# A change to a kernel

A Trainium2 kernel in Tile. Each change is traced through the code before it is run; then its result is given, and at the end why.

## The inputs

From the reference program:

~~~python
D_MODEL = 2048
BATCH = 1
SEQ = 256
DEPTH = 1
GLA_HEADS = 4
GLA_DK = (D_MODEL // 2) // GLA_HEADS
GLA_DV = D_MODEL // GLA_HEADS
GLA_GATE_RANK = 16
GLA_GATE_NORMALIZER = 16.0
GLA_CHUNK = 64
MLA_HEADS = 16
MLA_Q_RANK = D_MODEL // 4
MLA_KV_RANK = 512
MLA_NOPE = 128
MLA_ROPE = 64
MLA_V = 128
ROPE_THETA = 10000.0
Q_BLOCK = 128
FFN_HIDDEN = ((8 * D_MODEL // 3 + 255) // 256) * 256
NORM_EPS = 1e-6
N_MOD = 6
IN_WIDTHS = (GLA_HEADS * GLA_DK, GLA_HEADS * GLA_DK, GLA_HEADS * GLA_DV, GLA_HEADS * GLA_DV,
             GLA_GATE_RANK, MLA_Q_RANK, MLA_KV_RANK, MLA_ROPE, D_MODEL, D_MODEL)
IN_TOTAL = sum(IN_WIDTHS)
DEPTH_2 = 2
HEAD_DIM = 128
RET_HEADS = 6
RET_W = RET_HEADS * HEAD_DIM
RET_CHUNK = 128
DIFF_HEADS = 4
DIFF_QK = HEAD_DIM // 2
DIFF_W = DIFF_HEADS * HEAD_DIM
LRU_W = 768
LRU_BLOCKS = 8
LRU_BW = LRU_W // LRU_BLOCKS
CONV_W = 4
LRU_C = 8.0
D_MIX = RET_W + DIFF_W + LRU_W
D_IN = sum(SPLIT_SIZES)
EPS = 1e-6
_drawn_inputs = setup_inputs
def setup_inputs(seed=0):
    out = dict(first_inputs(seed))
    for name, value in second_inputs(seed + 1).items():
        if name != "x":
            out[name + "_2"] = value
    return out
def setup_inputs(seed=0):
    import zlib
    import numpy as np
    out = dict(_drawn_inputs(seed))
    spreads = {}
    factors = {'norm_mix_g': 5.543,
     'gla_onorm_g': 8.0,
     'mla_q_norm_g': 8.0,
     'mla_kv_norm_g': 8.0,
     'norm_ffn_g': 4.69,
     'lru_ba_2': 49.81,
     'lru_bx_2': 25.188}
    for name, (base, spread) in spreads.items():
        noise = np.random.default_rng([zlib.crc32(name.encode()), seed]).standard_normal(out[name].shape)
        drawn = base * np.exp(spread * noise) if base else spread * noise
        out[name] = __import__('jax').numpy.asarray(drawn.astype(out[name].dtype))
    for name, factor in factors.items():
        out[name] = (out[name] * factor).astype(out[name].dtype)
    return out
~~~

## The kernel

This version passes the check below. Parts that the changes do not touch are left out, as marked.

~~~python
import math
from contextlib import ExitStack
import numpy as np
import concourse.bass as bass
import concourse.tile as tile
from concourse import mybir
from concourse._compat import with_exitstack
F32 = mybir.dt.float32
F32R = mybir.dt.float32r
I32 = mybir.dt.int32
AF = mybir.ActivationFunctionType
ALU = mybir.AluOpType
AX = mybir.AxisListType
PSUM = bass.MemoryType.PSUM
P = 128
S = 256
D = 2048
KT = D // P
NT = S // P
EPS = 1e-6
FFN = 5632
O_Q, O_K, O_V, O_G, O_LAT, O_GA, O_GB = 0, 1024, 2048, 4096, 6144, 7248, 9296
N_LAT = 1104
L_GK, L_CQ, L_CKV, L_KR = 0, 16, 528, 1040
# ... lines 25 to 30 stand in the diff
    ident = np.eye(P, dtype=f)
    i = np.arange(P)
    cmask = np.where(i[None, :] <= i[:, None], 0.0, -1e30).astype(f)
    tri = ((i[:, None] <= i[None, :]) & (i[:, None] // 64 == i[None, :] // 64)).astype(f) / f(16.0)
    jj, ii = i[:, None], i[None, :]
    masks = [((ii // 128 == jj // 128) & (ii // 64 == 1) & (jj // 64 == 0))]
    for g in LEVELS:
        masks.append((ii // (2 * g) == jj // (2 * g)) & (ii // g % 2 == 1) & (jj // g % 2 == 0))
    masks.append(ii == jj)
# ... lines 40 to 45 left out
    rel = (np.arange(S)[None, :] - i[:, None]).astype(np.float64)
    dec = np.where(rel >= 0, np.exp(np.maximum(rel, 0)[None] * lg[:, None, None]), 0.0) * 128.0 ** -0.5
    dec = np.ascontiguousarray(dec.astype(f).transpose(1, 0, 2))
    return {"c_ident": ident, "c_cmask": cmask, "c_tri": tri, "c_gmask": np.ascontiguousarray(gmask),
            "c_inv": inv, "c_decay": dec}
@with_exitstack
def tile_two_blocks(ctx: ExitStack, tc: tile.TileContext, I: dict, out: bass.AP, stop=None):
    nc = tc.nc
    vec, act, pe = nc.vector, nc.scalar, nc.tensor
    pool = lambda name, bufs=1, **k: tc.tile_pool(name=name, bufs=bufs, **k)
# ... lines 56 to 63 stand in the diff
    px = ctx.enter_context(pool("px", 2, space=PSUM))
    def const(name, shape, src):
        t = cp.tile(shape, F32, name=name)
        nc.sync.dma_start(t, src)
        return t
    ident = const("ident", [P, P], I["c_ident"])
    x_in = I["x"][0]
    X = cp.tile([P, NT, D], F32, name="X")
    cs = ExitStack()
    stp = cs.enter_context(pool("stp"))
    stg = stp.tile([P, P], F32, name="stg")
    rows = lambda ap: ap.rearrange("(r p) -> r p", p=P)
    nc.sync.dma_start(stg[0:16], rows(I["c"][0]))
    nc.sync.dma_start(stg[16:32], rows(I["norm_mix_g"][0]))
    nc.sync.dma_start(stg[32:128], rows(I["ada_b"][0]))
    for t in range(NT):
        nc.sync.dma_start(X[:, t], x_in[t * P:(t + 1) * P, :])
    stg2 = stp.tile([64, P], F32, name="stg2")
    nc.sync.dma_start(stg2[0:16], rows(I["norm_ffn_g"][0]))
    for l in range(2):
        nc.sync.dma_start(stg2[16 + 16 * l:32 + 16 * l], rows(I["pre_norm_g_2"][l]))
    nc.sync.dma_start(stg2[48:52], rows(I["mla_q_norm_g"][0]))
    nc.sync.dma_start(stg2[52:56], rows(I["mla_kv_norm_g"][0]))
    nc.sync.dma_start(stg2[56:58], I["diff_subln_g_2"])
    nc.sync.dma_start(stg2[58:62], rows(I["gla_onorm_g"][0]))
    nc.sync.dma_start(stg2[62:64], I["diff_subln_g_2"])
    cmask = const("cmask", [P, P], I["c_cmask"])
    ones = cp.tile([P, P], F32, name="ones")
    vec.memset(ones, 1.0)
    def ptile(pool_, shape, tag):
        return pool_.tile(shape, F32, tag=tag, name=tag)
    def transpose_cols(src, n, w, name):
        ps = ptile(pt, [P, 4, P], "tp")
        pe.transpose(ps[0:w, 0, 0:n], src, ident[0:n, 0:n])
        t = cp.tile([w, n], F32, name=name)
# ... lines 99 to 102 left out
    cs.close()
    cT = cp.tile([P, KT], F32, name="cT")
    act.activation(cT, vc[:, 0:16], AF.Silu)
    g_mix, ada_bT = vc[:, 16:32], vc[:, 32:128]
    g_ffn = vc2[:, 0:16]
# ... lines 108 to 110 left out
    def rstd(ss, n, count, name):
        v = sm.tile([P, n], F32, tag="rs_v" + str(n), name="rs_v")
        y = sm.tile([P, n], F32, tag=name, name=name)
        w = sm.tile([P, n], F32, tag="rs_w" + str(n), name="rs_w")
        vec.tensor_scalar(v, ss, 1.0 / count, EPS, ALU.mult, ALU.add)
        vec.tensor_scalar(y.bitcast(I32), v.bitcast(I32), -0.5, 1597463007.0, ALU.mult, ALU.add)
        for _ in range(3):
            if n == 1:
                vec.tensor_scalar(w, y, y, v, ALU.mult, ALU.mult)
# ... lines 120 to 122 left out
            vec.tensor_scalar(w, w, -0.5, 0.5, ALU.mult, ALU.add)
            if n == 1:
                vec.scalar_tensor_tensor(y, y, w, y, ALU.mult, ALU.add)
# ... lines 126 to 129 left out
    def sumsq(src, dst):
        n = src.shape[-1]
        junk = ev.tile([P, 512], F32, tag="junk", name="junk", bufs=1)
        act.activation(junk[:, 0:n], src, AF.Square, accum_out=dst)
    def row_rstd(ssc, name):
        s = sm.tile([P, 1], F32, tag="ssum", name="ssum")
        vec.reduce_sum(s, ssc, axis=AX.X)
        return rstd(s, 1, D, name)
# ... lines 138 to 157 stand in the diff
            gb = blocks[g0:g0 + group]
            W = [wblock(w, r0, nk, n0, nw) for (_, r0, nk) in gb]
            for t in range(NT):
                sl = slice(t * P, (t + 1) * P)
                for bi, (k0, _, nk) in enumerate(gb):
                    H, L = W[bi]
                    for k in range(nk):
                        first = g0 + bi == 0 and k == 0
                        last = g0 + bi == nb - 1 and k == nk - 1
                        o = ps[t][:, 0:nw]
                        pe.matmul(o, AH[:, k0 + k, sl], L[:, k, 0:nw], start=first, stop=False)
                        pe.matmul(o, AH[:, k0 + k, sl], H[:, k, 0:nw], start=False, stop=False)
# ... lines 170 to 175 stand in the diff
        for q in range(n):
            pe.transpose(ps[:, q], src[:, q * P:(q + 1) * P], ident)
        sl = (slice(None), slice(k0, k0 + n), slice(t * P, (t + 1) * P))
        if gain is None:
            split(AH[sl], AL[sl], ps[:, 0:n])
            return
        tmp = ev.tile([P, 4, P], F32, tag="tT", name="tT", bufs=2)
        for q in range(n):
            if shift is None:
                act.mul(tmp[:, q], ps[:, q], gain[:, q:q + 1])
            else:
                act.activation(tmp[:, q], ps[:, q], AF.Identity, scale=gain[:, q:q + 1], bias=shift[:, q:q + 1])
        split(AH[sl], AL[sl], tmp[:, 0:n])
    def norm_to_T(src, r, A, t, gain, shift=None, width=D):
        for c in range(width // 512):
            xs = ev.tile([P, 512], F32, tag="ev", name="xs")
# ... lines 192 to 236 stand in the diff
        tl = lambda name, dt=F32: tp_.tile([P, NT, P], dt, name=name)
        pos_i = tp_.tile([P, 2, NT], I32, name="pos_i")
        pos_f = tp_.tile([P, 2, NT], F32, name="pos_f")
        nc.sync.dma_start(pos_i[:, 0], I["positions"][0].rearrange("(t p) -> p t", p=P))
        nc.sync.dma_start(pos_i[:, 1], I["positions_2"][0].rearrange("(t p) -> p t", p=P))
        inv = tp_.tile([P, P], F32, name="inv")
        nc.sync.dma_start(inv, I["c_inv"][0].partition_broadcast(P))
        vec.tensor_copy(pos_f, pos_i)
        ang = tl("ang")
        for t in range(NT):
            vec.tensor_scalar(ang[:, t, 0:32], inv[:, 0:32], pos_f[:, 0, t:t + 1], None, ALU.mult)
            vec.tensor_scalar(ang[:, t, 32:128], inv[:, 32:128], pos_f[:, 1, t:t + 1], None, ALU.mult)
        MAGIC = 1.5 * 2.0 ** 23
        TWO_PI = 2.0 * math.pi
        def parts(v, bits):
            res = []
            for b in bits:
                e = math.floor(math.log2(abs(v))) - b + 1
                p_ = float(np.float32(round(v / 2.0 ** e) * 2.0 ** e)) if b < 24 else float(np.float32(v))
                res.append(p_)
# ... lines 257 to 260 left out
        def wrap(v):
            vec.tensor_scalar(tmp, v, 1.0 / TWO_PI, MAGIC, ALU.mult, ALU.add)
            vec.tensor_scalar(tmp, tmp, MAGIC, None, ALU.subtract)
            for p_ in C2PI:
                vec.scalar_tensor_tensor(v, tmp, -p_, v, ALU.mult, ALU.add)
        def rnd(dst, src, q):
            vec.tensor_scalar(dst, src, MAGIC * q, None, ALU.add)
            vec.tensor_scalar(dst, dst, MAGIC * q, None, ALU.subtract)
        def fold(v, q):
# ... lines 270 to 273 left out
            acc = tl("fa%d" % int(math.log2(q)))
            vec.tensor_scalar(kk, kk, 1.0 / q, None, ALU.mult)
            vec.tensor_scalar(acc, kk, ca, None, ALU.mult)
            wrap(acc)
            vec.scalar_tensor_tensor(acc, kk, cb, acc, ALU.mult, ALU.add)
            return acc
# ... lines 280 to 287 left out
        vec.tensor_scalar(tmp, ang, -1.0, None, ALU.mult)
        vec.tensor_tensor(tmp, tmp, ang, ALU.max)
        vec.tensor_scalar(tmp, tmp, -1.0, math.pi / 2, ALU.mult, ALU.add)
        act.activation(trig[:, 0], tmp, AF.Sin)
    def rope(dst, src, t, c0, half, nh, tmp):
        cos = trig[:, 0, t, c0:c0 + half].unsqueeze(1)
        sin = trig[:, 1, t, c0:c0 + half].unsqueeze(1).broadcast_to([P, nh, half])
        s4 = src.rearrange("p (h c f) -> p h c f", c=2, f=half)
        d4 = dst.rearrange("p (h c f) -> p h c f", c=2, f=half)
        t4 = tmp.rearrange("p (h c f) -> p h c f", c=2, f=half)
        for c in range(2):
            vec.tensor_mul(d4[:, :, c], s4[:, :, c], cos.broadcast_to([P, nh, half]))
            vec.tensor_mul(t4[:, :, c], s4[:, :, 1 - c], sin)
# ... lines 301 to 319 stand in the diff
        cqT = (mp.tile([P, 4, S], F32R, name="cqh"), mp.tile([P, 4, S], F32R, name="cql"))
        ckT = (mp.tile([P, 4, S], F32R, name="ckh"), mp.tile([P, 4, S], F32R, name="ckl"))
        krT = mp.tile([P, S], F32, name="krT")
        gkT = cp.tile([17, S], F32, name="gkT")
        vec.memset(gkT, 1.0)
        for t in range(NT):
            for (o0, A, g, nm) in ((L_CQ, cqT, g_lq, "r_cq"), (L_CKV, ckT, g_lkv, "r_ck")):
                ss = sm.tile([P, 1], F32, tag="ss" + nm, name="ss")
                sumsq(lat[:, t, o0:o0 + 512], ss)
                norm_to_T(lat[:, t, o0:o0 + 512], rstd(ss, 1, 512, nm), A, t, g, None, 512)
            kr = ev.tile([P, 512], F32, tag="ev", name="kr")
            rope(kr[:, 0:64], lat[:, t, L_KR:L_KR + 64], t, 0, 32, 1, kr[:, 64:128])
            vec.tensor_copy(kr[:, 64:128], kr[:, 0:64])
            ps = ptile(pt, [P, 4, P], "tp")
            pe.transpose(ps[:, 0], kr[:, 0:128], ident)
            vec.tensor_copy(krT[:, t * P:(t + 1) * P], ps[:, 0])
            ps = ptile(pt, [P, 4, P], "tp")
            pe.transpose(ps[0:16, 0], lat[:, t, 0:16], ident)
            vec.tensor_copy(gkT[0:16, t * P:(t + 1) * P], ps[0:16, 0])
# ... lines 339 to 347 stand in the diff
                qr = ev.tile([P, 256], F32, tag="qr", name="qr", bufs=1)
                act.copy(q[:, 0:384], ps)
                q3 = q[:, 0:384].rearrange("p (h f) -> p h f", h=2)
                s4 = q3[:, :, 128:192].rearrange("p h (c f) -> p h c f", c=2)
                d4 = qr[:, 0:128].rearrange("p (h c f) -> p h c f", h=2, c=2)
                t4 = qr[:, 128:256].rearrange("p (h c f) -> p h c f", h=2, c=2)
# ... lines 354 to 360 left out
                pst = ptile(pt, [P, 4, P], "tp")
                pe.transpose(pst[:, 0], q[:, 0:128], ident)
                pe.transpose(pst[:, 1], q[:, 192:320], ident)
                pe.transpose(pst[:, 2], qr[:, 0:128], ident)
                act.copy(qT[:, :, t * P:(t + 1) * P], pst[:, 0:3])
            def ev_kv(t, ps):
                k = ev.tile([P, 512], F32, tag="ev", name="k")
                p4 = ps.rearrange("p (h c f) -> p h c f", h=2, c=2)
                act.copy(k[:, 0:256].rearrange("p (h f) -> p h f", h=2), p4[:, :, 0])
                act.copy(v[:, t], p4[:, :, 1])
                pst = ptile(pt, [P, 4, P], "tp")
                for hh in range(2):
                    pe.transpose(pst[:, hh], k[:, hh * P:(hh + 1) * P], ident)
                act.copy(kT[:, :, t * P:(t + 1) * P], pst[:, 0:2])
            lin(cqT, wuq, pr * 384, 384, ev_q)
            lin(ckT, wukv, pr * 512, 512, ev_kv)
            return qT, kT, v
        def mla_att(pr, qT, kT, v):
            for hh in range(2):
                ps = ptile(px, [P, 512], "px")
                r64 = slice(hh * 64, hh * 64 + 64)
                segs = ((0, 0, 128), (1, 128, 256))
                for (t, o0, nk) in segs:
                    pe.matmul(ps[:, o0:o0 + nk], qT[:, hh, t * P:(t + 1) * P], kT[:, hh, 0:nk], start=True, stop=False)
                    pe.matmul(ps[:, o0:o0 + nk], qT[r64, 2, t * P:(t + 1) * P], krT[r64, 0:nk], start=False, stop=True)
                dg = ps[:, 0:384].rearrange("p (b f) -> p b f", f=P)[:, 0:3:2]
                vec.tensor_tensor(dg, dg, cmask.unsqueeze(1).broadcast_to([P, 2, P]), ALU.add)
                mx = sm.tile([P, 2], F32, tag="mx", name="mx")
                e = ev.tile([P, 384], F32, tag="e", name="e", bufs=2)
                den = sm.tile([P, 2], F32, tag="den", name="den")
                for (t, o0, nk) in segs:
                    vec.reduce_max(mx[:, t:t + 1], ps[:, o0:o0 + nk], axis=AX.X)
                vec.tensor_scalar(mx, mx, -SC, None, ALU.mult)
                for (t, o0, nk) in segs:
                    act.activation(e[:, o0:o0 + nk], ps[:, o0:o0 + nk], AF.Exp, scale=SC, bias=mx[:, t:t + 1],
                                   accum_out=den[:, t:t + 1])
                vec.reciprocal(den, den)
                for (t, o0, nk) in segs:
                    vec.tensor_scalar(e[:, o0:o0 + nk], e[:, o0:o0 + nk], den[:, t:t + 1], None, ALU.mult)
                pst = ptile(pt, [P, 4, P], "tp")
                for b in range(3):
                    pe.transpose(pst[:, b], e[:, b * P:(b + 1) * P], ident)
                pT = ev.tile([P, 3, P], F32, tag="pT", name="pT", bufs=2)
                vec.tensor_copy(pT, pst[:, 0:3])
                po = ptile(px, [P, 512], "px")
                pe.matmul(po[:, 0:256], v[:, 0, hh], pT[:, 0:2].rearrange("p b f -> p (b f)"), start=True, stop=False)
# ... lines 407 to 412 stand in the diff
            if prev is not None:
                mla_att(pr - 1, *prev)
            prev = cur
# ... lines 416 to 430 stand in the diff
        gp = c2.enter_context(pool("glap"))
        gp2 = c2.enter_context(pool("glap2", 2))
        gmask = gp.tile([P, 8, P], F32, name="gmask")
# ... lines 434 to 442 stand in the diff
            nc.sync.dma_start(gkw[0:16], I["gla_gk_w"][0, :, hc])
            nc.sync.dma_start(gkw[16:17], I["gla_gk_b"][0:1, hc])
            for t in range(NT):
                ps = ptile(px, [P, 512], "px")
                z = ps[:, 0:256]
                pe.matmul(z, gkT[:, t * P:(t + 1) * P], gkw, start=True, stop=True)
                e = ev.tile([P, 384], F32, tag="e", name="ge", bufs=2)[:, 0:256]
                u = ev.tile([P, 512], F32, tag="ev", name="gu")
# ... lines 451 to 453 left out
                vec.tensor_scalar(b, e, 1.0, None, ALU.add)
                act.activation(a, b, AF.Ln)
                vec.scalar_tensor_tensor(b, b, -1.0, e, ALU.add, ALU.subtract)
                vec.tensor_sub(a, b, a)
                vec.scalar_tensor_tensor(la[:, t], z, 0.0, a, ALU.min, ALU.add)
            ps = ptile(px, [P, 512], "px")
            for f in range(2):
                for t in range(NT):
                    pe.matmul(ps[:, f * S + t * P:f * S + (t + 1) * P], la[:, t, f * P:(f + 1) * P], tri,
                              start=True, stop=True)
# ... lines 464 to 471 stand in the diff
                    act.copy(q[:, 0:256], ps)
                    pst = ptile(pt, [P, 4, P], "tp")
                    for f_ in range(2):
                        pe.transpose(pst[:, f_], q[:, f_ * P:(f_ + 1) * P], ident)
                    act.copy(qkT[:, 2 * j:2 * j + 2, t * P:(t + 1) * P], pst[:, 0:2])
                return f
            def ev_v(t, ps):
                act.copy(v[:, t], ps)
            lin(h, w_in, O_Q + hd * 256, 256, ev_qk(0))
            lin(h, w_in, O_K + hd * 256, 256, ev_qk(1))
            lin(h, w_in, O_V + hd * 512, 512, ev_v)
            return qkT, v
        def gla_att(hd, bT, qkT, v):
            att = gp.tile([P, 2, P], F32, tag="att", name="att")
            attx = gp.tile([P, P], F32, tag="attx", name="attx")
            q3, k3 = qkT[:, 0:2], qkT[:, 2:4]
# ... lines 488 to 490 left out
            def fold_level(g):
                d = gp2.tile([P, 2, S], F32, tag="gd", name="gd")
                qk = gp2.tile([P, 2, S], F32, tag="gqk", name="gqk")
                b0, b1 = halves(bT, g)
                d0, d1 = halves(d, g)
                n = b0.shape[1]
                last = b0[:, :, g - 1:g].broadcast_to([P, n, g])
                vec.tensor_sub(d0, last, b0)
# ... lines 499 to 504 left out
                k0, k1 = halves(k3, g)
                o0, o1 = halves(qk, g)
                vec.tensor_mul(o0, k0, d0)
# ... lines 508 to 510 left out
            for m in range(4):
                ps = ptile(px, [P, 512], "px")
                for j in range(2):
# ... lines 514 to 519 left out
                    for t in range(NT):
                        sl = slice(t * P, (t + 1) * P)
# ... lines 522 to 525 left out
                for j in range(2):
# ... lines 527 to 529 left out
                    else:
                        ms = ev.tile([P, 256], F32, tag="qr", name="ms", bufs=1)
# ... lines 532 to 534 left out
            d = gp2.tile([P, 2, S], F32, tag="gd", name="gdx")
            qk = gp2.tile([P, 2, S], F32, tag="gqk", name="gqkx")
            for f in range(2):
# ... lines 538 to 540 left out
                vec.tensor_scalar(d[:, f, 0:64], bT[:, f, 0:64], -1.0, e0, ALU.mult, ALU.add)
                vec.tensor_scalar(d[:, f, 0:64], d[:, f, 0:64], e1, None, ALU.add)
                vec.tensor_scalar(d[:, f, 64:128], bT[:, f, 64:128], -1.0, e1, ALU.mult, ALU.add)
                vec.tensor_copy(d[:, f, 128:192], bT[:, f, 128:192])
                vec.tensor_scalar(d[:, f, 192:256], bT[:, f, 192:256], e2, None, ALU.add)
            act.activation(d, d, AF.Exp)
            vec.tensor_mul(qk[:, :, 0:128], k3[:, :, 0:128], d[:, :, 0:128])
            vec.tensor_mul(qk[:, :, 128:256], q3[:, :, 128:256], d[:, :, 128:256])
            ps = ptile(px, [P, 512], "px")
# ... lines 550 to 556 stand in the diff
                    pe.matmul(ps, attx, v[:, 0], start=True, stop=False)
                pe.matmul(ps, att[:, t], v[:, t], start=t == 0, stop=True)
                ss = sm.tile([P, 1], F32, tag="ssgo%d" % t, name="ss")
                act.copy(o[:, t], ps)
                sumsq(ps, ss)
                r = rstd(ss, 1, 512, "r_go%d" % t)
                vec.tensor_scalar(o[:, t], o[:, t], r, None, ALU.mult)
            return o
        def gla_out(hd, o):
            def ev_g(t, ps):
                s = ev.tile([P, 512], F32, tag="ev", name="gs")
# ... lines 568 to 570 left out
            lin(h, w_in, O_G + hd * 512, 512, ev_g)
        prev = None
        for hd in range(4):
            bT = gla_gate(hd)
            pj = gla_proj(hd)
            o = gla_att(hd, bT, *pj)
            gla_out(hd, o)
    if stop == "gla":
        return
# ... lines 580 to 632 stand in the diff
            a = new_T(op, "o")
            for j in range(nch):
                cn = (n0 + j) * 512
                sg = {}
                def ev_g1(t, ps):
                    s = ev.tile([P, 512], F32, tag="ev", name="fs")
                    act.activation(s, ps, AF.Silu)
                    sg[t] = s
                def ev_u1(t, ps, j=j):
                    vec.tensor_mul(sg[t], sg[t], ps)
# ... lines 643 to 650 stand in the diff
            for n in range(4):
                def ev_d(t, ps, n=n):
                    c = slice(n * 512, (n + 1) * 512)
                    s = ev.tile([P, 512], F32, tag="ev", name="dg")
                    vec.tensor_mul(s, ps, gf[:, c])
                    vec.tensor_add(X[:, t, c], X[:, t, c], s)
                    if last:
                        sumsq(X[:, t, c], ssx[t][:, n:n + 1])
                blocks = [(k, (n0 * 4 + k) * P, 4) for k in range(0, nch * 4, 4)]
                lin(a, w2, n * 512, 512, ev_d, blocks)
            n0 += nch
    if stop == "ffn":
        return dump()
    c_blk.close()
    def row_bcast(pool_, name, src):
        r = pool_.tile([P, D], F32, name=name)
        nc.sync.dma_start(r, src.partition_broadcast(P))
        return r
    with ExitStack() as c2:
        rowp = c2.enter_context(pool("rowp3"))
        fg = row_bcast(rowp, "fg", I["final_norm_g"])
        ssn = [sm.tile([P, 4], F32, tag="ssn%d" % t, name="ssn") for t in range(NT)]
        for t in range(NT):
            r = row_rstd(ssx[t], "r_x%d" % t)
            for c in range(4):
                sl = slice(c * 512, (c + 1) * 512)
                vec.scalar_tensor_tensor(X[:, t, sl], X[:, t, sl], r, fg[:, sl], ALU.mult, ALU.mult)
                sumsq(X[:, t, sl], ssn[t][:, c:c + 1])
        ssx = ssn
    if stop == "final":
        return dump()
    for l in range(2):
        h = new_T(hp, "h")
        for t in range(NT):
            norm_to_T(X[:, t], row_rstd(ssx[t], "r_x%d" % t), h, t, g_pre[l])
        wi, wo = I["w_in_2"][l], I["w_out_2"][l]
        lam_init = 0.8 - 0.6 * math.exp(-0.3 * l)
        with ExitStack() as c1:
            kp = c1.enter_context(pool("kp%d" % l))
            y = kp.tile([P, NT, D], F32, name="y")
            hl, ro, do = y[:, :, 0:768], y[:, :, 768:1536], y[:, :, 1536:2048]
            sub_g = kp.tile([P, 1], F32, name="sub_g")
            vec.tensor_scalar(sub_g, vc2[:, 56 + l:57 + l], 1.0 - lam_init, None, ALU.mult)
            with ExitStack() as c2:
                up = c2.enter_context(pool("up%d" % l))
                rp = c2.enter_context(pool("rp%d" % l))
                rp2 = c2.enter_context(pool("rp2%d" % l, 2))
                st = up.tile([64, 96], F32, name="st")
                r96 = lambda ap: ap.rearrange("(r p) -> r p", p=96)
                for j in range(4):
                    nc.sync.dma_start(st[8 * j:8 * j + 8], r96(I["lru_conv_w_2"][l, j]))
                for j, nm in enumerate(("lru_conv_b_2", "lru_ba_2", "lru_bx_2", "lru_lambda_2")):
                    nc.sync.dma_start(st[32 + 8 * j:40 + 8 * j], r96(I[nm][l]))
                ps = ptile(pt, [P, 4, P], "tp")
                pe.transpose(ps[0:96, 0, 0:64], st, ident[0:64, 0:64])
# ... lines 706 to 709 left out
                vec.tensor_scalar(ls[:, 0], lam, -1.0, None, ALU.mult)
                vec.tensor_tensor(ls[:, 0], ls[:, 0], lam, ALU.min)
                act.activation(ls[:, 1], ls[:, 0], AF.Exp)
                vec.tensor_scalar(ls[:, 2], ls[:, 1], 2.0, None, ALU.add)
# ... lines 714 to 716 left out
                vec.tensor_scalar(ls[:, 4], ls[:, 3], 2.0 / 17, 2.0 / 15, ALU.mult, ALU.add)
                for c_ in (13, 11, 9, 7, 5, 3, 1):
                    vec.tensor_mul(ls[:, 4], ls[:, 4], ls[:, 3])
                    vec.tensor_scalar(ls[:, 4], ls[:, 4], 2.0 / c_, None, ALU.add)
# ... lines 721 to 725 left out
                vec.tensor_scalar(lsp, ls[:, 5], 8.0, None, ALU.mult)
                vec.tensor_scalar(lsn, ls[:, 5], -8.0, None, ALU.mult)
                lxs = hl
                def ev_lx(c):
                    def f(t, ps):
                        act.copy(lxs[:, t, c * 384:(c + 1) * 384], ps)
                    return f
                for c in range(2):
                    lin(h, wi, U_X + c * 384, 384, ev_lx(c))
                def lru(bq):
                    xp = up.tile([96, 4, S + 3], F32, tag="xp", name="xp")
                    xc = up.tile([96, 4, S], F32, tag="xc", name="xc")
                    rr = up.tile([96, 4, S], F32, tag="rr", name="rr")
                    ii = up.tile([96, 4, S], F32, tag="ii", name="ii")
                    wa = up.tile([96, 4, 96], F32, tag="wa", name="wa")
                    wx = up.tile([96, 4, 96], F32, tag="wx", name="wx")
                    bs = slice(bq * 4, bq * 4 + 4)
                    nc.sync.dma_start(wa, I["lru_wa_2"][l, bs].rearrange("b k j -> k b j"))
                    nc.sync.dma_start(wx, I["lru_wx_2"][l, bs].rearrange("b k j -> k b j"))
                    vec.memset(xp[:, :, 0:3], 0.0)
                    for t in range(NT):
                        ps = ptile(pt, [P, 4, P], "tp")
                        for b in range(4):
                            c0 = (bq * 4 + b) * 96
                            pe.transpose(ps[0:96, b], lxs[:, t, c0:c0 + 96], ident)
                        act.copy(xp[:, :, 3 + t * P:3 + (t + 1) * P], ps[0:96])
                    for b in range(4):
                        bb = bq * 4 + b
                        col = lambda j: lc[:, 8 * j + bb:8 * j + bb + 1]
                        vec.tensor_scalar(xc[:, b], xp[:, b, 0:S], col(0), col(4), ALU.mult, ALU.add)
                        for j in range(1, 4):
                            vec.scalar_tensor_tensor(xc[:, b], xp[:, b, j:j + S], col(j), xc[:, b], ALU.mult, ALU.add)
                        for (w_, dst, j) in ((wa, rr, 5), (wx, ii, 6)):
                            ps = ptile(px, [P, 512], "px")
                            pe.matmul(ps[0:96, 0:S], w_[:, b], xc[:, b], start=True, stop=True)
                            act.activation(dst[:, b], ps[0:96, 0:S], AF.Sigmoid, bias=col(j))
# ... lines 762 to 766 left out
                    sq = xp[:, :, 0:S]
                    act.activation(sq, rr, AF.Square)
                    vec.scalar_tensor_tensor(xc, sq, 1.0, xc, ALU.add, ALU.mult)
                    act.activation(xc, xc, AF.Sqrt)
                    vec.tensor_mul(ii, ii, xc)
                    for b in range(4):
                        vec.tensor_tensor_scan(xc[:, b], rr[:, b], ii[:, b], 0.0, ALU.mult, ALU.add)
                    for t in range(NT):
                        ps = ptile(pt, [P, 4, P], "tp")
                        for b in range(4):
                            pe.transpose(ps[:, b, 0:96], xc[:, b, t * P:(t + 1) * P], ident[0:96, 0:96])
                        act.copy(hl[:, t, bq * 384:(bq + 1) * 384].rearrange("p (b f) -> p b f", b=4), ps[:, :, 0:96])
                decay = rp.tile([P, 3, S], F32, name="decay")
                def ret(c):
                    qkT = rp.tile([P, 6, S], F32, tag="qkT", name="rqkT")
                    v = rp.tile([P, NT, 384], F32, tag="v", name="rv")
                    def ev_qk(j):
                        def f(t, ps):
                            q = ev.tile([P, 512], F32, tag="ev", name="rq")
                            tm = ev.tile([P, 384], F32, tag="e", name="rt", bufs=2)
                            rope(q[:, 0:384], ps, t, 32, 64, 3, tm)
                            pst = ptile(pt, [P, 4, P], "tp")
                            for hh in range(3):
                                pe.transpose(pst[:, hh], q[:, hh * P:(hh + 1) * P], ident)
                            act.copy(qkT[:, 3 * j:3 * j + 3, t * P:(t + 1) * P], pst[:, 0:3])
# ... lines 792 to 835 left out
                qkT = rp.tile([P, 2, 4, S], F32, tag="qkT", name="dqkT")
                dv = rp.tile([P, NT, 512], F32, tag="v", name="dv")
                def ev_dqk(j):
                    def f(t, ps):
                        q = ev.tile([P, 512], F32, tag="ev", name="dq")
                        tm = ev.tile([P, 512], F32, tag="ev", name="dt")
                        rope(q, ps, t, 96, 32, 8, tm)
                        pst = ptile(pt, [P, 4, P], "tp")
                        for hh in range(4):
                            pe.transpose(pst[:, hh], q[:, hh * P:(hh + 1) * P], ident)
                        act.copy(qkT[:, j, :, t * P:(t + 1) * P], pst)
# ... lines 847 to 853 left out
                for hh in range(4):
                    es = []
                    den = sm.tile([P, 4], F32, tag="dden", name="dden")
                    for cc in range(2):
# ... lines 858 to 863 left out
                        dg = ps[:, 0:384].rearrange("p (b f) -> p b f", f=P)[:, 0:3:2]
# ... lines 865 to 880 left out
                    pst = ptile(pt, [P, 4, P], "tp")
# ... lines 882 to 897 left out
            with ExitStack() as c2:
                rowp = c2.enter_context(pool("rowp4%d" % l))
                mT = new_T(rowp, "o")
                def ev_gate(o, k0, nk, gain=None):
                    def f(t, ps):
                        s = ev.tile([P, 512], F32, tag="ev", name="gt")[:, 0:nk * P]
                        act.activation(s, ps, AF.Silu)
                        vec.tensor_mul(s, s, o[:, t])
                        to_T(s, mT, k0, t, nk, gain)
# ... lines 907 to 912 left out
                blocks = [(k, k * P, 4) for k in (12, 8, 4, 0)]
# ... lines 914 to 921 left out
                ssx = [sm.tile([P, 4], F32, tag="ssc%d" % t, name="ssx") for t in range(NT)]
# ... lines 923 to 954 left out
~~~

## The check

Each version is built for the chip and then run in the instruction-level simulator with its race detector on. The run must end, and the outputs must be finite and agree with the reference within bounds. A version can fail by a data race, a semaphore race, a deadlock, NaN or inf, wrong values, a read of memory that it has not written, or a refusal by the build. The simulator fills memory that was never written with NaN and refuses most reads of bytes that still belong to an earlier tile. Tile gives a tile its slot at its first write; tiles of one tag take their slots in the order in which the code first writes them, while other ready work may be reordered; a deadlock over slots is found when the kernel is built. The race detector takes semaphore waits and drains, with what follows from them, as order. Queue order serves between TensorE's matmuls and transposes, except in the row-tile case below; on another engine it does not order a compute instruction's write after an earlier compute instruction's read, whatever the distance. It also counts as data races, when nothing orders them, two engines on one PSUM bank and 32-partition quadrant, reads included; two matmuls from different row tiles of one tiling mode into one bank and quadrant; and two Pool instructions in which different Q7 cores both read or both write the same 16 partitions, the cores being counted from each operand's start partition. A wait on an engine's compute instruction covers its earlier compute instructions. Most reads of SBUF or PSUM bytes last written under another tensor's name are refused, padding included.

## Change 1, to the kernel above

~~~diff
--- before.py
+++ after.py
@@ -25,6 +25,8 @@
 R_Q, R_K, R_V, R_G = 0, 768, 1536, 2304
 D_Q, D_K, D_V, D_G = 3072, 3584, 4096, 4608
 U_X, U_G = 5120, 5888
+BK, RB, WB = 2, 4, 6
+AHEAD = 3
 LEVELS = (32, 16, 8, 4, 2, 1)
 def shape_constants():
     f = np.float32
@@ -56,8 +58,8 @@
     outf = out[0]
     cp = ctx.enter_context(pool("cp"))
     sm = ctx.enter_context(pool("sm", 2))
-    rawp = ctx.enter_context(pool("rawp", 2))
-    wp = ctx.enter_context(pool("wp", 4))
+    rawp = ctx.enter_context(pool("rawp", RB))
+    wp = ctx.enter_context(pool("wp", WB))
     ev = ctx.enter_context(pool("ev", 3))
     pm = ctx.enter_context(pool("pm", 4, space=PSUM))
     pt = ctx.enter_context(pool("pt", 2, space=PSUM))
@@ -138,20 +140,23 @@
     def split(H, L, src):
         act.copy(H, src)
         vec.tensor_sub(L, src, H.bitcast(F32))
-    def wload(w, r0, nk, n0, nw):
-        r = rawp.tile([P, 4, 512], F32, tag="raw", name="raw")
+    def wload(w, r0, nk, n0, nw, rp_=None):
+        r = (rp_ or rawp).tile([P, BK, 512], F32, tag="raw", name="raw")
         nc.sync.dma_start(r[:, 0:nk, 0:nw], w[r0:r0 + nk * P, n0:n0 + nw].rearrange("(k p) n -> p k n", p=P))
         return r
     def wblock(w, r0, nk, n0, nw):
         r = wload(w, r0, nk, n0, nw)
-        H = wp.tile([P, 4, 512], F32R, tag="wh", name="wh")
-        L = wp.tile([P, 4, 512], F32R, tag="wl", name="wl")
+        H = wp.tile([P, BK, 512], F32R, tag="wh", name="wh")
+        L = wp.tile([P, BK, 512], F32R, tag="wl", name="wl")
         split(H[:, 0:nk, 0:nw], L[:, 0:nk, 0:nw], r[:, 0:nk, 0:nw])
         return H, L
+    hook = [False]
     def lin(A, w, n0, nw, evac, blocks=None, group=2):
         AH, AL = A
         if blocks is None:
             blocks = [(k, k * P, 4) for k in range(0, AH.shape[1], 4)]
+        blocks = [(k0 + i, r0 + i * P, min(BK, nk - i)) for (k0, r0, nk) in blocks for i in range(0, nk, BK)]
+        group = group * 4 // BK
         ps = [ptile(pm, [P, 512], "pm") for _ in range(NT)]
         nb = len(blocks)
         for g0 in range(0, nb, group):
@@ -170,6 +175,9 @@
                         pe.matmul(o, AL[:, k0 + k, sl], H[:, k, 0:nw], start=False, stop=last)
                 if g0 + group >= nb:
                     evac(t, ps[t][:, 0:nw])
+            if hook[0]:
+                for _ in range((sum(b[2] for b in gb) + 3) // 4):
+                    ada_step()
     def to_T(src, A, k0, t, n=4, gain=None, shift=None):
         AH, AL = A
         ps = ptile(pt, [P, 4, P], "tp")
@@ -192,45 +200,44 @@
             vec.tensor_scalar(xs, src[:, c * 512:(c + 1) * 512], r, None, ALU.mult)
             to_T(xs, A, c * 4, t, 4, gain[:, c * 4:c * 4 + 4], None if shift is None else shift[:, c * 4:c * 4 + 4])
     ada_w = I["ada_w"][0]
-    def ada_acc(pool_, n0):
-        acc = pool_.tile([P, 512], F32, tag="acc", name="acc", bufs=2)
-        for kg in range(4):
-            r = wload(ada_w, kg * 512, 4, n0, 512)
-            for k in range(4):
-                col = cT[:, kg * 4 + k:kg * 4 + k + 1]
+    def ada_steps(ci, n):
+        acc = ap.tile([P, 512], F32, tag="acc", name="acc", bufs=2)
+        for kg in range(KT // BK):
+            r = wload(ada_w, kg * BK * P, BK, ci * D + n * 512, 512, arp[-1])
+            for k in range(BK):
+                col = cT[:, kg * BK + k:kg * BK + k + 1]
                 if kg == 0 and k == 0:
                     vec.tensor_scalar(acc, r[:, k], col, None, ALU.mult)
                 else:
                     vec.scalar_tensor_tensor(acc, r[:, k], col, acc, ALU.mult, ALU.add)
-        return acc
-    def ada_cols(pool_, ci, n, dst):
-        acc = ada_acc(pool_, ci * D + n * 512)
+            if kg < KT // BK - 1:
+                yield
         ps = ptile(px, [P, 512], "px")
         for q in range(4):
             pe.matmul(ps[:, q:q + 1], acc[:, q * P:(q + 1) * P], ones[:, 0:1], start=True, stop=True)
-        vec.tensor_add(dst[:, n * 4:n * 4 + 4], ps[:, 0:4], ada_bT[:, ci * 16 + n * 4:ci * 16 + n * 4 + 4])
-    def ada_row(pool_, ci, n, dst):
-        acc = ada_acc(pool_, ci * D + n * 512)
+        c = slice(n * 4, n * 4 + 4)
+        vec.tensor_add(mod[:, ci, c], ps[:, 0:4], ada_bT[:, ci * 16 + n * 4:ci * 16 + n * 4 + 4])
+        g = {1: g_mix, 4: g_ffn}.get(ci)
+        if g is not None:
+            vec.scalar_tensor_tensor(mod[:, ci, c], mod[:, ci, c], 1.0, g[:, c], ALU.add, ALU.mult)
+        yield
+    arp = [None]
+    late = (0 for ci in (2, 4, 3, 5) for n in range(4) for _ in ada_steps(ci, n))
+    def ada_step():
+        next(late, None)
+    def gate_row(ci, n, dst):
+        dg = ev.tile([P, 4, P], F32, tag="tT", name="dg", bufs=2)
+        for q in range(4):
+            vec.tensor_scalar(dg[:, q], ident, mod[:, ci, n * 4 + q:n * 4 + q + 1], None, ALU.mult)
         ps = ptile(px, [P, 512], "px")
-        pe.matmul(ps, ones, acc, start=True, stop=True)
-        vec.tensor_add(dst[:, n * 512:(n + 1) * 512], ps, dst[:, n * 512:(n + 1) * 512])
-    mod = cp.tile([P, 4, KT], F32, name="mod")
-    with ExitStack() as c2:
-        ap = c2.enter_context(pool("ap"))
-        for n in range(4):
-            ada_cols(ap, 1, n, mod[:, 1])
-            ada_cols(ap, 0, n, mod[:, 0])
-    vec.scalar_tensor_tensor(mod[:, 1], mod[:, 1], 1.0, g_mix, ALU.add, ALU.mult)
+        pe.matmul(ps, ones, dg.rearrange("p q n -> p (q n)"), start=True, stop=True)
+        vec.tensor_copy(dst, ps)
+    mod = cp.tile([P, 6, KT], F32, name="mod")
+    ap = ctx.enter_context(pool("ap"))
     hp = ctx.enter_context(pool("hp"))
     def new_T(pool_, name, kt=KT):
         return (pool_.tile([P, kt, S], F32R, tag=name + "h", name=name + "h"),
                 pool_.tile([P, kt, S], F32R, tag=name + "l", name=name + "l"))
-    h = new_T(hp, "h")
-    for t in range(NT):
-        ssc = sm.tile([P, 4], F32, tag="ssc%d" % t, name="ssc")
-        for c in range(4):
-            sumsq(X[:, t, c * 512:(c + 1) * 512], ssc[:, c:c + 1])
-        norm_to_T(X[:, t], row_rstd(ssc, "r_x%d" % t), h, t, mod[:, 1], mod[:, 0])
     trig = cp.tile([P, 2, NT, P], F32, name="trig")
     with ExitStack() as c2:
         tp_ = c2.enter_context(pool("trigp"))
@@ -301,19 +308,59 @@
         vec.tensor_sub(d4[:, :, 0], d4[:, :, 0], t4[:, :, 0])
         vec.tensor_add(d4[:, :, 1], d4[:, :, 1], t4[:, :, 1])
     w_in = I["w_in"][0]
+    dp = ctx.enter_context(pool("dp", space=bass.MemoryType.DRAM))
+    ga_dram = dp.tile([NT, 4, P, 512], F32, name="ga_dram")
     c_blk = ExitStack()
     op = c_blk.enter_context(pool("op"))
-    dp = ctx.enter_context(pool("dp", space=bass.MemoryType.DRAM))
-    m_dram = dp.tile([NT, 4, P, 512], F32, name="m_dram")
+    h = new_T(hp, "h")
+    xT = op.tile([P, KT, S], F32, tag="oh", name="xT")
+    lat = op.tile([P, NT, N_LAT], F32, tag="ol", name="lat")
+    for t in range(NT):
+        ssc = sm.tile([P, 4], F32, tag="ssc%d" % t, name="ssc")
+        for c in range(4):
+            sumsq(X[:, t, c * 512:(c + 1) * 512], ssc[:, c:c + 1])
+        r = row_rstd(ssc, "r_x%d" % t)
+        for c in range(4):
+            xs = ev.tile([P, 512], F32, tag="ev", name="xs")
+            vec.tensor_scalar(xs, X[:, t, c * 512:(c + 1) * 512], r, None, ALU.mult)
+            ps = ptile(pt, [P, 4, P], "tp")
+            for q in range(4):
+                pe.transpose(ps[:, q], xs[:, q * P:(q + 1) * P], ident)
+            act.copy(xT[:, c * 4:c * 4 + 4, t * P:(t + 1) * P], ps)
+    with ExitStack() as c2:
+        gap = c2.enter_context(pool("gap"))
+        gap2 = c2.enter_context(pool("gap2"))
+        arp.append(c2.enter_context(pool("arp", 3)))
+        ga = gap.tile([P, NT, D], F32, name="ga")
+        cols = [(O_LAT + c * 368, 368, lat, c * 368, 0) for c in range(3)]
+        cols += [(O_GB + c * 512, 512, X, c * 512, 1) for c in range(4)]
+        cols += [(O_GA + c * 512, 512, ga, c * 512, 2) for c in range(4)]
+        ahead = [(0 for ci in (1, 0) for _ in ada_steps(ci, g)) for g in range(4)] + [iter(())]
+        for g in range(4):
+            for _ in ahead[g]:
+                pass
+            ht = gap2.tile([P, 4, S], F32, tag="ht", name="ht")
+            for k in range(4):
+                kt = g * 4 + k
+                vec.tensor_scalar(ht[:, k], xT[:, kt], mod[:, 1, kt:kt + 1], mod[:, 0, kt:kt + 1], ALU.mult, ALU.add)
+            ks = slice(g * 4, g * 4 + 4)
+            split(h[0][:, ks], h[1][:, ks], ht)
+            for ic, (n0, nw, part, c0, kind) in enumerate(cols):
+                def ev_part(t, ps):
+                    pa = part[:, t, c0:c0 + nw]
+                    if g == 0:
+                        act.copy(pa, ps)
+                        return
+                    vec.tensor_add(pa, ps, pa)
+                    if g == 3 and kind:
+                        act.activation(pa, pa, AF.Sigmoid)
+                        if kind == 2:
+                            nc.sync.dma_start(ga_dram[t, c0 // 512], pa)
+                lin(h, w_in, n0, nw, ev_part, [(g * 4, g * 512, 4)], 1)
+                for _ in range(AHEAD):
+                    next(ahead[g + 1], None)
+        arp.pop()
     oT = new_T(op, "o")
-    Xf = X.rearrange("p t d -> p (t d)")
-    lat = Xf[:, 0:NT * N_LAT].rearrange("p (t d) -> p t d", t=NT)
-    def ev_lat(c):
-        def f(t, ps):
-            act.copy(lat[:, t, c * 368:c * 368 + 368], ps)
-        return f
-    for c in range(3):
-        lin(h, w_in, O_LAT + c * 368, 368, ev_lat(c))
     with ExitStack() as c2:
         mp = c2.enter_context(pool("mlap"))
         mp2 = c2.enter_context(pool("mlap2", 2))
@@ -339,9 +386,8 @@
         wuq, wukv = I["mla_wuq"][0], I["mla_wukv"][0]
         SC = 192.0 ** -0.5
         def mla_proj(pr):
-            b0 = (2208, 0)[pr % 2]
-            qT = Xf[:, b0:b0 + 768].rearrange("p (b s) -> p b s", b=3)
-            kT = Xf[:, b0 + 768:b0 + 1280].rearrange("p (b s) -> p b s", b=2)
+            qT = mp2.tile([P, 3, S], F32, tag="qT", name="qT")
+            kT = mp2.tile([P, 2, S], F32, tag="kT", name="kT")
             v = mp2.tile([P, NT, 2, P], F32, tag="v", name="v")
             def ev_q(t, ps):
                 q = ev.tile([P, 512], F32, tag="ev", name="q")
@@ -407,6 +453,7 @@
                 pe.matmul(po[:, 128:256], v[:, 1, hh], pT[:, 2], start=False, stop=True)
                 kt = pr * 2 + hh
                 split(oT[0][:, kt], oT[1][:, kt], po[:, 0:256])
+        hook[0] = True
         prev = None
         for pr in range(8):
             cur = mla_proj(pr)
@@ -416,15 +463,9 @@
         mla_att(7, *prev)
         mla_wo = I["mla_wo"][0]
         for n in range(4):
-            sg = {}
-            def ev_gb(t, ps):
-                s = ev.tile([P, 512], F32, tag="ev", name="sg")
-                act.activation(s, ps, AF.Sigmoid)
-                sg[t] = s
             def ev_mo(t, ps, n=n):
-                vec.tensor_mul(sg[t], ps, sg[t])
-                nc.sync.dma_start(m_dram[t, n], sg[t])
-            lin(h, w_in, O_GB + n * 512, 512, ev_gb)
+                c = slice(n * 512, (n + 1) * 512)
+                vec.tensor_mul(X[:, t, c], ps, X[:, t, c])
             lin(oT, mla_wo, n * 512, 512, ev_mo)
     oT = new_T(op, "o")
     with ExitStack() as c2:
@@ -434,9 +475,8 @@
         nc.sync.dma_start(gmask, I["c_gmask"])
         tri = gp.tile([P, P], F32, name="tri")
         nc.sync.dma_start(tri, I["c_tri"])
-        xv = lambda i, k: Xf[:, i * 1024:(i + 1) * 1024].rearrange("p (k n) -> p k n", k=k)
         def gla_gate(hd):
-            la = Xf[:, 3072:3584].rearrange("p (t n) -> p t n", t=NT)
+            la = gp.tile([P, NT, 256], F32, tag="la", name="la")
             bT = gp2.tile([P, 2, S], F32, tag="bT", name="bT")
             gkw = gp.tile([17, 256], F32, tag="gkw", name="gkw")
             hc = slice(hd * 256, (hd + 1) * 256)
@@ -464,8 +504,8 @@
             vec.tensor_copy(bT, ps.rearrange("p (f s) -> p f s", f=2))
             return bT
         def gla_proj(hd):
-            qkT = xv(0, 4)
-            v = xv(1, NT)
+            qkT = gp.tile([P, 4, S], F32, tag="qkT", name="qkT")
+            v = gp.tile([P, NT, 512], F32, tag="gv", name="gv")
             def ev_qk(j):
                 def f(t, ps):
                     q = ev.tile([P, 512], F32, tag="ev", name="gq")
@@ -550,7 +590,7 @@
             for f in range(2):
                 pe.matmul(ps[:, 0:P], qk[:, f, 0:P], qk[:, f, P:2 * P], start=f == 0, stop=f == 1)
             vec.tensor_scalar(attx, ps[:, 0:P], 1.0 / 16.0, None, ALU.mult)
-            o = xv(2, NT)
+            o = gp.tile([P, NT, 512], F32, tag="go", name="go")
             for t in range(NT):
                 ps = ptile(px, [P, 512], "px")
                 if t == 1:
@@ -580,53 +620,43 @@
     gla_wo, w_out = I["gla_wo"][0], I["w_out"][0]
     with ExitStack() as c2:
         rowp = c2.enter_context(pool("rowp"))
-        gm = rowp.tile([P, D], F32, name="gm")
-        nc.sync.dma_start(gm, I["ada_b"][0, 2 * D:3 * D].partition_broadcast(P))
-        for n in range(4):
-            ada_row(rowp, 2, n, gm)
-        sga = X
-        for n in range(4):
-            def ev_ga(t, ps, n=n):
-                act.activation(sga[:, t, n * 512:(n + 1) * 512], ps, AF.Sigmoid)
-            lin(h, w_in, O_GA + n * 512, 512, ev_ga)
         mT = new_T(hp, "h")
         for n in range(4):
             def ev_go(t, ps, n=n):
                 c = slice(n * 512, (n + 1) * 512)
                 s = ev.tile([P, 512], F32, tag="ev", name="mg")
-                mr = rowp.tile([P, 512], F32, tag="xr", name="mr", bufs=2)
-                nc.sync.dma_start(mr, m_dram[t, n])
-                vec.tensor_mul(s, ps, sga[:, t, c])
-                vec.tensor_add(s, s, mr)
+                gr = rowp.tile([P, 512], F32, tag="xr", name="gr", bufs=2)
+                nc.sync.dma_start(gr, ga_dram[t, n])
+                vec.tensor_mul(s, ps, gr)
+                vec.tensor_add(s, s, X[:, t, c])
                 to_T(s, mT, n * 4, t)
             lin(oT, gla_wo, n * 512, 512, ev_go)
         ssx = [sm.tile([P, 4], F32, tag="ssc%d" % t, name="ssx") for t in range(NT)]
         for n in range(4):
-            def ev_wo(t, ps, n=n):
+            gm = rowp.tile([P, 512], F32, tag="gm", name="gm", bufs=2)
+            gate_row(2, n, gm)
+            def ev_wo(t, ps, n=n, gm=gm):
                 c = slice(n * 512, (n + 1) * 512)
                 xr = rowp.tile([P, 512], F32, tag="xr", name="xr", bufs=2)
                 nc.sync.dma_start(xr, x_in[t * P:(t + 1) * P, c])
                 s = ev.tile([P, 512], F32, tag="ev", name="yg")
-                vec.tensor_mul(s, ps, gm[:, c])
+                vec.tensor_mul(s, ps, gm)
                 vec.tensor_add(X[:, t, c], s, xr)
                 sumsq(X[:, t, c], ssx[t][:, n:n + 1])
             lin(mT, w_out, n * 512, 512, ev_wo)
-            ada_cols(rowp, 4, n, mod[:, 3])
-            ada_cols(rowp, 3, n, mod[:, 2])
-    vec.scalar_tensor_tensor(mod[:, 3], mod[:, 3], 1.0, g_ffn, ALU.add, ALU.mult)
     def dump():
         for t in range(NT):
             nc.sync.dma_start(outf[t * P:(t + 1) * P, :], X[:, t])
+        c_blk.close()
     if stop == "mix":
         return dump()
     h = new_T(hp, "h")
     for t in range(NT):
-        norm_to_T(X[:, t], row_rstd(ssx[t], "r_x%d" % t), h, t, mod[:, 3], mod[:, 2])
+        norm_to_T(X[:, t], row_rstd(ssx[t], "r_x%d" % t), h, t, mod[:, 4], mod[:, 3])
     w1, w2 = I["ffn_w_in"][0], I["ffn_w_down"][0]
     with ExitStack() as c2:
         rowp = c2.enter_context(pool("rowp2"))
         gf = rowp.tile([P, D], F32, name="gf")
-        nc.sync.dma_start(gf, I["ada_b"][0, 5 * D:6 * D].partition_broadcast(P))
         n0 = 0
         thirds = (4, 4, 3)
         for ti, nch in enumerate(thirds):
@@ -643,8 +673,11 @@
                     to_T(sg[t], a, j * 4, t)
                 lin(h, w1, cn, 512, ev_g1)
                 lin(h, w1, FFN + cn, 512, ev_u1)
-                if ti == 0:
-                    ada_row(rowp, 5, j, gf)
+            if ti == 0:
+                for _ in late:
+                    pass
+                for n in range(4):
+                    gate_row(5, n, gf[:, n * 512:(n + 1) * 512])
             last = ti == len(thirds) - 1
             if last:
                 ssx = [sm.tile([P, 4], F32, tag="ssc%d" % t, name="ssx") for t in range(NT)]
~~~

### Trace

1. The hunks, in order.
- Constants: `BK, RB, WB = 2, 4, 6`, `AHEAD = 3`.
- `rawp` gets 4 slots, `wp` 6 slots for each of `wh` and `wl`.
- `wload` and `wblock` tiles become `[P, 2, 512]`; `wload` takes a pool. `lin` cuts blocks into pairs and doubles `group`.
- `lin` calls `ada_step()` after each group once `hook[0]` is set.
- `ada_steps(ci, n)` is a generator that writes `mod[:, ci, 4n:4n+4]` (tags `acc`, `raw`, `px`). `late` and `gate_row` (tags `tT`, `px`) are new, `mod` is `[P, 6, 16]`, and pool `ap` becomes permanent.
- New prologue: `xT` (tag `oh`), `lat` (tag `ol`), `ga`, `ht`, pool `arp`, list `ahead`, partial sums in `lat`, `X` and `ga`, and `ga_dram`.
- `qT` and `kT` move to `mp2`.
- `hook[0] = True` is set before the MLA loop.
- `ev_mo` multiplies into `X`.
- `la`, `qkT`, `v` and `o` move to `gp` (three hunks).
- `ev_go` reads `ga_dram` and `X`; `gm` comes from `gate_row(2, n)`; the FFN norm uses `mod[:, 4]` and `mod[:, 3]`.
- `late` is drained, then `gate_row(5, n)` fills `gf`.

2. Does `lin` still fit its slots? The default 16 k-tiles give 8 blocks of 2 and `group = 2*4//2 = 4`, so 4 `wh` and 4 `wl` tiles are live against 6 slots. In the prologue `[(g*4, g*512, 4)]` becomes `(4g, 512g, 2)` and `(4g+2, 512g+256, 2)` with group 2. `last` uses the new `nb` and `first` is `g0 + bi == 0 and k == 0`, so `start` falls once and `stop` falls once. A `raw` tile is freed by its `split`, or by two vector instructions in `ada_steps`, and none is held across a `yield`. No slot cycle arises here.

3. SBUF space, in bytes per partition. The Trainium skill, "SBUF — State Buffer", gives about 208 KiB usable, taken here as about 212,800.
- Permanent pools, and op, which is open until `c_blk.close()`: rawp 16384, wp 49152, ap 4096, hp 32768, op 32768, and ev 19456 (junk 2048, ev 6144, tT 4096, qr 1024, e 3072, pT 3072). These sum to 154624.
- cp: X 16384, three squares 1536, trig 2048, gkT 1024, vc 512, vc2 256, cT 64, mod 384, which is 22208. The running sum is 176832.
- Prologue: ga 16384, ht 4096, arp 12288, which is 32768; total 209600.
- MLA: mp 17408 and mp2 14336; total 208576.
- GLA: gp 21504 and gp2 12288; total 210624, leaving about 2,200.

The 20 printed `sm` tags at 2 slots of 32 bytes take 1280. Further tags may stand in left-out lines, so the total cannot be closed. The printed lines fit with about 1 KiB spare.

4. Do the shared tags `oh` and `ol` lock up? `op` has one slot per tag. `xT` is last read at g = 3 of the prologue. `lat` (8832 bytes in a 16384 slot) is last read in the `cqT`/`krT`/`gkT` loop. `oT` is first written by `split(oT[0][:, kt], oT[1][:, kt], ...)` in `mla_att`, which is traced after both. The releases do not depend on `oT`.

5. Is `late` far enough along at each read? One chunk gives 7 + 1 = 8 yields, and the eighth comes after the write of `mod`, so 16 chunks need 128 steps.
- `mla_proj`: 16 calls with 4 k-tiles, `(4+3)//4 = 1` step each, 16 in all.
- `mla_wo`: 4 calls × 2 groups × 2 steps, reaching 32, so `ci = 2` is complete.
- GLA: 4 heads × 4 calls × 4 steps, reaching 96, so `ci = 4` and `ci = 3` are complete.
- `gla_wo` reaches 112 and `w_out` reaches 128, so `ci = 5` is complete.

`gate_row(2, n)` runs after step 112 and the FFN norm after step 128. `arp[-1]` is `None` after `arp.pop()`, which selects `rawp`. In `late`, `ci` and `n` are the generator expression's own variables and advance with it. Every such read follows its write.

6. Who writes `mod[:, 1]` and `mod[:, 0]` before the prologue reads them? The line is
`ahead = [(0 for ci in (1, 0) for _ in ada_steps(ci, g)) for g in range(4)] + [iter(())]`.
A generator expression evaluates only its outermost iterable at creation, here `(1, 0)`. The call `ada_steps(ci, g)` is evaluated when the generator is advanced, and `g` is a closure over the list comprehension's variable. All four generators share that variable. It holds 3 when the comprehension ends, and the later `for g in range(4):` binds the function's own `g`, a different variable. Each of `ahead[0]` to `ahead[3]` therefore runs `ada_steps(1, 3)` and `ada_steps(0, 3)`.

7. The loop by hand.
- g = 0: draining `ahead[0]` loads `ada_w` columns 2048 + 1536 and 1536, with `c = slice(12, 16)`. It writes `mod[:, 1, 12:16]` and `mod[:, 0, 12:16]`, and `mod` gets its slot there. Then k = 0, kt = 0 issues `vec.tensor_scalar(ht[:, k], xT[:, kt], mod[:, 1, kt:kt + 1], mod[:, 0, kt:kt + 1], ALU.mult, ALU.add)`. This reads bytes 64..67 and 0..3 of each row of `mod`, while the bytes written are 112..127 and 48..63.
- g = 1: `ahead[1]`, advanced 33 times against 16 steps, rewrites columns 12:16. The reads are columns 4:8.
- g = 2 reads columns 8:12.
- g = 3 reads columns 12:16, the only written ones.

The old writers, `ada_cols(ap, 1, n, mod[:, 1])` and `ada_cols(ap, 0, n, mod[:, 0])`, are removed. `late` covers only `ci` in (2, 4, 3, 5), there is no memset of `mod`, and the tile is created inside the diff, so no earlier left-out line can fill it. Columns 0:12 of rows 0 and 1 are read without ever being written, on every schedule.

8. The remaining places.
- `act.copy(pa, ps)` into `X` at g = 0 follows the `sumsq` and `xs` reads of the same tile, and Tile tracks that write after read.
- Each column range of `lat`, `X` and `ga` is written at g = 0 before the adds; 3 × 368 = 1104.
- `ev_part` is called inside the same trip of `lin`, so its `g`, `c0` and `nw` are current.
- `vec.tensor_add(pa, ps, pa)` has one PSUM input. The Trainium skill, "PSUM — Partial Sum Buffer", allows VectorE at most one.
- `ga_dram[t, c0 // 512]` is written at g = 3 for all 8 pieces before `ev_go` reads it through the DRAM pool tile.
- `gate_row` multiplies `ones` by diagonal blocks into a 512-column fp32 output, one bank, and so broadcasts `mod[:, ci]` along the row. The bias `ada_bT` is already included.
- The `px` tile in `ada_steps` is written and read within one step, and no other `px` tile is held across a `lin`.

9. Weighing. The space refusal of step 3 would come first, but it is only possible: the printed tiles fit. No deadlock was found in steps 2, 4 or 8. The fault of steps 6 and 7 is certain and is met at the first `ht` instruction of g = 0, ahead of every later use. It is a read of `mod` bytes that nothing wrote. If the read were let through, the NaN fill would spread through `ht` and `h` to the output, so NaN is the second candidate. The forecast is failure by the read of unwritten memory.

Verdict before the run: it reads memory that it has not written, or goes out of bounds (chance of passing: 3 in 100).

### Result

The version read memory that it had not written, or went out of bounds.

~~~text
RuntimeError: Attempt to read data for sbuf tensor mod_115 (id: 15) accessed memory that's uninitialized
~~~

## Trying a fix

Steps 6 and 7 found this fault. The message names `mod_115`, the tile `mod`, whose columns 0:12 in rows 1 and 0 stay unwritten. A repair must fix each generator's own `g` at creation in `ahead`; `late` needs no such change.

~~~diff
--- before.py
+++ after.py
@@ -336,5 +336,5 @@
         cols += [(O_GB + c * 512, 512, X, c * 512, 1) for c in range(4)]
         cols += [(O_GA + c * 512, 512, ga, c * 512, 2) for c in range(4)]
-        ahead = [(0 for ci in (1, 0) for _ in ada_steps(ci, g)) for g in range(4)] + [iter(())]
+        ahead = [(0 for ci, ng in ((1, g), (0, g)) for _ in ada_steps(ci, ng)) for g in range(4)] + [iter(())]
         for g in range(4):
             for _ in ahead[g]:
~~~

The outermost iterable is evaluated at creation, so each generator carries its own pair of `ci` and `g`. Draining `ahead[g]` then writes columns 4g:4g+4 of both rows before `ht` reads them; 33 advances cover the 16 steps of the next one. Tile sizes and instruction counts stay as they were, and the build already accepted the space. The remaining risk is a fault behind the first read, in values or in races; the trace found none. Chance of passing: 88 in 100.

The patched version passed the check.

The run confirms that binding each pair when its generator is made supplies the missing columns, and that the check meets no second fault behind the read; the patched version was not run on a chip. The patch cures the fault: each group now computes the columns that it reads. It gives up no overlap and no part of the change. Draining `ahead[g + 1]` before its reads stays as written.

## Why change 1 failed

Python's closure rule, applied to the code, decides the case: a generator expression evaluates its outermost iterable when it is made and everything after that when it is advanced. Before the change, `ada_cols` was called directly for all four `n` ahead of the first read. A chip would be harmed too (not run): by the code, 12 of the 16 k-tiles of `h` would take scale and shift from stale bytes.

The trace in hindsight. Steps 6 and 7 hold and decided it. Step 3 rested on left-out lines for the `sm` tags and took the widths of `vc` and `vc2` unprinted. The first result settles that doubt: the simulator ran, so the build found space and no slot deadlock. It also settles step 9's second candidate: the read was refused before NaN could spread. The trace named no second fault, and the patched version showed none.

To carry over. When a change defers the tracing of instructions into generators built in a comprehension or loop, check which value each loop variable holds when the generator is advanced, since a generator expression evaluates only its outermost iterable at creation. Then list the columns actually written against the columns first read.
